# Two-layer HGRN and GLA trunk with memory attention and gated FFN

A Trainium2 kernel in Tile, and a series of changes to it. Each change is traced through the code, then its result is given.

The kernel runs 256 tokens through two layers, HGRN mixing and then GLA mixing, each with attention over a memory, an output projection and a gated feed-forward, and closes with a scaled norm. The residual `h` stays in SBUF, weights stream in by DMA, and projection matmuls work on high and low `F32R` parts, some through a seven-product block scheme in `project_two`. All PSUM tiles share the tag `bank` with eight slots, and most work tiles have one or two slots per tag. Transposes, scores and readouts are queued as pieces with `later` or `due` and traced between matmul blocks by `step`, `flush` or the keyed `mark`. Tile orders the engines from the accesses in the traced code and hands out slots in first-write order.

## The inputs

The reference program's inputs, by name, type and shape:

~~~text
x: float32 [1, 256, 2048]
mem: float32 [1, 256, 2048]
norm_mix: float32 [2, 2048]
norm_ffn: float32 [2, 2048]
norm_mem: float32 [2048]
norm_final: float32 [2048]
hgrn_w_in: float32 [1, 2048, 6656]
hgrn_lb_logits: float32 [1, 1536]
hgrn_onorm: float32 [1, 128]
gla_w_in: float32 [1, 2048, 5136]
gla_w_gk: float32 [1, 16, 768]
gla_b_gk: float32 [1, 768]
gla_onorm: float32 [1, 384]
w_mem_kv: float32 [2, 2048, 1024]
w_out: float32 [2, 2048, 2048]
w_gate_up: float32 [2, 2048, 11264]
w_down: float32 [2, 5632, 2048]
~~~

## The kernel

This version passes the check below. Parts that the changes do not touch are left out, as marked.

~~~python
from contextlib import ExitStack
import numpy as np
import concourse.bass as bass
import concourse.tile as tile
from concourse import mybir
from concourse._compat import with_exitstack
F32 = mybir.dt.float32
F32R = mybir.dt.float32r
BF16 = mybir.dt.bfloat16
U8 = mybir.dt.uint8
AF = mybir.ActivationFunctionType
ALU = mybir.AluOpType
AX = mybir.AxisListType
P = 128
T = 256
NT = T // P
D = 2048
KT = D // P
NQ = KT // 4
MIX = 1536
XA = 512
XH = 4
DFF = 5632
GR = 16
DK = 192
DV = 384
EPS = 1e-6
LEVELS = (1, 2, 4, 8, 16, 32, 64)
@with_exitstack
def trunk_kernel(ctx: ExitStack, tc: tile.TileContext, x, mem, norm_mix, norm_ffn, norm_mem,
                 norm_final, hgrn_w_in, hgrn_lb_logits, hgrn_onorm, gla_w_in, gla_w_gk,
                 gla_b_gk, gla_onorm, w_mem_kv, w_out, w_gate_up, w_down, c_ident, c_mask, out):
    nc = tc.nc
    const = ctx.enter_context(tc.tile_pool(name="const", bufs=1))
    wts = ctx.enter_context(tc.tile_pool(name="wts", bufs=1))
    away = ctx.enter_context(tc.tile_pool(name="away", bufs=1, space=bass.MemoryType.DRAM))
    opp = ctx.enter_context(tc.tile_pool(name="opp", bufs=8))
    work = ctx.enter_context(tc.tile_pool(name="work", bufs=1))
    small = ctx.enter_context(tc.tile_pool(name="small", bufs=4))
    psum = ctx.enter_context(tc.tile_pool(name="psum", bufs=8, space=bass.MemoryType.PSUM))
    def bank(name):
        return psum.tile([P, 512], F32, tag="bank", name=name)
    mm_ps = aux_ps = bank
    ident = const.tile([P, P], F32, name="ident")
# ... lines 45 to 47 left out
    for q, tg in enumerate(("F", "K", "Q", "sc")):
        mtok.append(work.tile([P, NT, 512], F32, tag=tg, name=f"mtok{q}"))
    def load_mem(q):
        nc.sync.dma_start(out=mtok[q], in_=mem_v[:, :, q * 512:(q + 1) * 512])
    load_mem(0)
    mrow = work.tile([P, P], F32, tag="T", name="mrow")
    nc.gpsimd.memset(mrow, 0.0)
    nc.sync.dma_start(out=mrow[0:KT, :], in_=norm_mem.rearrange("(k p) -> k p", p=P))
    prow = work.tile([P, P], F32, tag="scx", name="prow")
    nc.gpsimd.memset(prow, 0.0)
    h = const.tile([P, NT, D], F32, name="h")
    mask = const.tile([P, len(LEVELS) + 1, 64], U8, name="mask")
    mhalf = const.tile([P, 32], F32, name="mhalf")
    nc.vector.memset(mhalf, -0.5)
    gm = const.tile([P, KT], F32, name="gm")
    pm = aux_ps("pm")
    nc.tensor.transpose(out=pm[:, 0:P], in_=mrow, identity=ident)
    nc.vector.tensor_copy(gm, pm[:, 0:KT])
    pv = const.tile([P, P], F32, name="pv")
    g_mix = [pv[:, 0:16], pv[:, 16:32]]
    g_ffn = [pv[:, 32:48], pv[:, 48:64]]
    g_mem = gm
    g_ho = pv[:, 76:77]
    b_gk = [pv[:, 77:81], pv[:, 81:85]]
    g_go = pv[:, 85:88]
    lbt = const.tile([P, 4, 12], F32, name="lbt")
    lb = lbt[:, 2, :]
    oml = lbt[:, 3, :]
    def load_x(i):
        x_v = x[0].rearrange("(t p) d -> p t d", p=P)
        nc.sync.dma_start(out=h[:, :, i * 512:(i + 1) * 512], in_=x_v[:, :, i * 512:(i + 1) * 512])
    def load_params():
# ... lines 80 to 86 left out
        for r0, src in rows:
            nc.sync.dma_start(out=prow[r0:r0 + src.shape[0], :], in_=src)
        bgk = gla_b_gk[0].rearrange("(h c) -> h c", c=DK)
        nc.sync.dma_start(out=prow[77:81, :], in_=bgk[:, 0:P])
        nc.sync.dma_start(out=prow[81:85, 0:DK - P], in_=bgk[:, P:DK])
        maskf = work.tile([P, len(LEVELS) + 1, 64], F32, tag="Q", name="maskf")
        nc.sync.dma_start(out=maskf, in_=c_mask)
        pp = aux_ps("pp")
        nc.tensor.transpose(out=pp[:, 0:P], in_=prow, identity=ident)
        nc.vector.tensor_copy(pv, pp[:, 0:P])
        nc.gpsimd.tensor_copy(mask, maskf)
        lg = pv[:, 64:76]
        nc.vector.tensor_tensor(out=lbt[:, 0, :], in0=lg, in1=lg, op=ALU.subtract)
        nc.scalar.activation(out=lbt[:, 1, :], in_=lbt[:, 0, :], func=AF.Exp)
        nc.vector.reciprocal(out=lbt[:, 2, :], in_=lbt[:, 1, :])
        nc.vector.tensor_tensor(out=lbt[:, 1, :], in0=lbt[:, 1, :], in1=lbt[:, 2, :], op=ALU.mult)
        nc.vector.tensor_tensor(out=lb, in0=lbt[:, 1, :], in1=lbt[:, 1, :], op=ALU.subtract)
        nc.vector.tensor_scalar(out=oml, in0=lb, scalar1=-1.0, scalar2=1.0, op0=ALU.mult, op1=ALU.add)
    class Engine:
        kept = False
        def __init__(self, engine):
            self.engine = engine
        def __getattr__(self, name):
            func = getattr(self.engine, name)
            def issue(*args, **kwargs):
                ins = func(*args, **kwargs)
                if Engine.kept:
                    tc.keep_in_program_order(ins)
                return ins
            return issue
    pe, ve, ac = Engine(nc.tensor), Engine(nc.vector), Engine(nc.scalar)
    waiting = []
    def due(key, work):
        waiting.append((key, len(waiting), work))
        waiting.sort(key=lambda w: w[0])
    def mark(key):
        while waiting and waiting[0][0] <= key:
            waiting.pop(0)[2]()
    def rstd(ss, n, dim, name):
        v = small.tile([P, 8], F32, tag="rv", name=f"{name}_v")
        r = small.tile([P, 8], F32, tag="rr", name=f"{name}_r")
        ve.tensor_scalar(out=v[:, 0:n], in0=ss, scalar1=1.0 / dim, scalar2=EPS, op0=ALU.mult, op1=ALU.add)
        nc.gpsimd.tensor_tensor(out=r[:, 0:n], in0=v[:, 0:n], in1=mhalf[:, 0:n], op=ALU.pow)
        return r
    def square_sum(src, acc, name):
        junk = work.tile([P, 512], BF16, tag="junk", name=f"junk_{name}")
        ac.activation(out=junk[:, 0:src.shape[1]], in_=src, func=AF.Square, accum_out=acc)
    class Quad:
        def __init__(self, tag, name):
            self.h = opp.tile([P, 4, T], F32R, tag=tag, name=f"{name}h")
            self.l = opp.tile([P, 4, T], F32R, tag=tag, name=f"{name}l")
        def x(self, k, t):
            return self.h[:, k, t * P:(t + 1) * P], self.l[:, k, t * P:(t + 1) * P]
        def put(self, k, n, ps, gain=None):
            ho = self.h[:, k:k + n, :].rearrange("p k t -> p (k t)")
            lo = self.l[:, k:k + n, :].rearrange("p k t -> p (k t)")
# ... lines 143 to 149 left out
    def transposes(srcs, name):
        ps = aux_ps(name)
        turns(ps, [src(t) for src in srcs for t in range(NT)])
        return ps
    def turns(ps, srcs):
        for i, src in enumerate(srcs):
            pe.matmul(ps[:, i * P:(i + 1) * P], src, ident, start=i == 0, stop=i == len(srcs) - 1,
                             is_transpose=True, skip_group_check=True)
    def make_quad(quad, src, gains, same=False):
        for j in range(2):
            ps = transposes([lambda t, k=2 * j + i: src(k, t) for i in range(2)], f"tp_{quad.h.name}{j}")
            if gains is None or same:
                quad.put(2 * j, 2, ps, gains(0) if gains else None)
            else:
                for i in range(2):
                    quad.put(2 * j + i, 1, ps[:, i * T:(i + 1) * T], gains(2 * j + i))
        return quad
    pending = []
    def later(*pieces):
        pending.extend(pieces)
    def step():
        if pending:
            piece = pending.pop(0)
            if piece:
                piece()
    def flush():
        while pending:
            step()
    n_w = [0]
    def side(shape, name):
        return wts.tile(shape, F32, tag="parts", name=name, bufs=6)
    def new_raw():
        i = n_w[0]
        n_w[0] += 1
        return i, wts.tile([P, 4, 512], F32, tag="raw", name=f"raw{i}", bufs=3)
    def split(src, name, by=2):
        n, m = src.shape[1:]
        if n == 1:
            both = wts.tile([P, 2, 1, 512], F32R, tag="part", name=f"parts{name}", bufs=2)
        else:
            both = wts.tile([P, 2, 2, 512], F32R, tag="parts", name=f"parts{name}", bufs=6)
        for k in range(0, n, by):
            j = min(k + by, n)
            ac.copy(out=both[:, 0, k:j, 0:m], in_=src[:, k:j, :])
            ve.tensor_tensor(out=both[:, 1, k:j, 0:m], in0=src[:, k:j, :],
                                    in1=both[:, 0, k:j, 0:m].bitcast(F32), op=ALU.subtract)
        return [(both[:, 0, k, 0:m], both[:, 1, k, 0:m]) for k in range(n)]
    def weights(w, k0, nk, c0, n):
        i, raw = new_raw()
        m = 1 if i == 0 else nk
        for j in range(0, nk, m):
            nc.sync.dma_start(out=raw[:, j:j + m, 0:n],
                              in_=w[(k0 + j) * P:(k0 + j + m) * P, c0:c0 + n].rearrange("(k p) c -> p k c", p=P))
        return [p for k in range(0, nk, 2) for p in split(raw[:, k:k + 2, 0:n], f"{i}_{k}", 1 if i == 0 else 2)]
    def project(quads, order, w, c0, n, name, parts=None, prep=None, by_tile=None, onto=None, key=None):
        parts = parts or [(0, n)]
        ps = [[mm_ps(f"{name}_{i}_{t}") for t in range(NT)] for i in range(len(parts))]
        if by_tile is None:
            groups = [([qi], range(NT)) for qi in range(len(order))]
        else:
            groups = [(range(len(order)), [t]) for t in range(NT)]
        got = {}
        for qis, ts in groups:
            for qi in qis:
                q = order[qi]
                if prep:
                    prep(q)
                if qi not in got:
                    got[qi] = weights(w, 4 * q, 4, c0, n)
                    if key is not None:
                        mark(key + qi)
                    if onto and qi == 0:
                        for t in range(NT):
                            ac.copy(out=ps[0][t], in_=onto(t))
                for k, (hi, lo) in enumerate(got[qi]):
                    if key is None and (k == 2 or (k == 0 and qi > 0)):
                        step()
                    first = qi == 0 and k == 0 and not onto
                    last = qi == len(order) - 1 and k == 3
                    for t in ts:
                        xh, xl = quads[q].x(k, t)
                        for i, (o, m) in enumerate(parts):
                            acc = ps[i][t][:, 0:m]
                            free = dict(skip_group_check=True) if onto else {}
                            pe.matmul(acc, xh, hi[:, o:o + m], start=first, stop=False, **free)
                            pe.matmul(acc, xh, lo[:, o:o + m], start=False, stop=False, **free)
                            pe.matmul(acc, xl, hi[:, o:o + m], start=False, stop=last, **free)
            if by_tile is not None:
                by_tile(ts[0], ps[0][ts[0]])
        return ps if len(parts) > 1 else ps[0]
    PAIRS = "SSOSSOSB"
    HOMES = (("hq", "hq"),) * 4 + (("F", "K"), ("T", "sc"), ("Q", None), ("v", "gate"))
    FACTORS = {"S": ("x10", "x00", "x01", "x11", "s", "d0", "u", "z"), "O": ("x10", "x00", "x01", "x11", "d0", "d1"),
               "B": ("x10", "x00", "x01", "x11", "s", "d0", "u", "z", "d1")}
    class Forms:
        def __init__(self, p, name):
# ... lines 246 to 249 left out
            if tl is None:
                both = work.tile([P, 2, n, P], F32R, tag=th, name=f"{name}hl")
                self.h, self.l = both[:, 0], both[:, 1]
            else:
                pool = opp if th == "hq" else work
                self.h = pool.tile([P, n, P], F32R, tag=th, name=f"{name}h")
                self.l = pool.tile([P, n, P], F32R, tag=tl, name=f"{name}l")
            self.name = name
        def get(self, name):
            i = self.names.index(name)
            return self.h[:, i, :], self.l[:, i, :]
        def put(self, ps, gains):
            g = work.tile([P, 8, P], F32, tag="stg", name=f"{self.name}g", bufs=2)
            for k in range(2):
                ac.activation(out=g[:, 2 * k:2 * k + 2, :], in_=ps[:, 2 * k * P:(2 * k + 2) * P].rearrange(
                    "p (a t) -> p a t", t=P), func=AF.Copy, scale=gains[k])
            tt = ve.tensor_tensor
            def parts(i, j, n):
                ac.copy(out=self.h[:, i:i + n, :], in_=g[:, j:j + n, :])
                tt(out=self.l[:, i:i + n, :], in0=g[:, j:j + n, :], in1=self.h[:, i:i + n, :].bitcast(F32), op=ALU.subtract)
            if self.kind == "O":
# ... lines 271 to 273 left out
            ve.scalar_tensor_tensor(out=g[:, 4, :], in0=g[:, 0, :], scalar=-1.0, in1=g[:, 3, :],
                                           op0=ALU.mult, op1=ALU.subtract)
            tt(out=g[:, 5, :], in0=g[:, 1, :], in1=g[:, 0, :], op=ALU.subtract)
            tt(out=g[:, 6, :], in0=g[:, 3, :], in1=g[:, 5, :], op=ALU.subtract)
# ... lines 278 to 282 left out
    TIMES = {"S": (1,) * 7, "O": (0, 2, 2, 2, 2, 0, 0), "H": (0, 2, 2, 2, 1, 0, 1)}
    def load_pair(raw, w, p, c0, c1, n):
        for j, c in ((slice(0, 4, 3), c0), (slice(1, 3), c1)):
            nc.sync.dma_start(out=raw[:, j, 0:n],
                              in_=w[2 * p * P:(2 * p + 2) * P, c:c + n].rearrange("(k p) c -> p k c", p=P))
    def seven(i, raw, between=None):
        n = raw.shape[2]
        tt = ve.tensor_tensor
# ... lines 291 to 300 left out
    class Pair:
        MORE = ("s", "d0", "u", "z")
        def __init__(self, name, more):
            self.main = opp.tile([P, 2, 4, P], F32R, tag="hq", name=f"{name}x")
            self.more = opp.tile([P, 2, 4, P], F32R, tag="tq", name=f"{name}m") if more else None
            self.name = name
        def x(self, k, t):
            return self.main[:, 0, 2 * k + t, :], self.main[:, 1, 2 * k + t, :]
        def get(self, name):
            if name in self.MORE:
                i = self.MORE.index(name)
                return self.more[:, 0, i, :], self.more[:, 1, i, :]
            return self.x(int(name[2]), int(name[1]))
        def put(self, ps, gains):
# ... lines 315 to 322 left out
            g = work.tile([P, 8, P], F32, tag="stg", name=f"{self.name}g", bufs=2)
# ... lines 324 to 335 left out
    class Pairs:
        def __init__(self, a, b):
            self.pairs = a, b
        def x(self, k, t):
            return self.pairs[k // 2].x(k % 2, t)
    def project_two(pairs, plan, w, c0, c1, n, name, give, view=lambda ps: ps):
        ps, out = {}, []
        sevens, plains = iter(range(len(PAIRS))), iter(range(plan.count("S"), len(PAIRS)))
        left = {b: plan.count("S") * (b < 8) + 2 * plan.count("-") * (b in (2, 3, 4, 8)) for b in range(1, 9)}
        def product(b, left_factor, right):
            first = b not in ps
            if first:
                ps[b] = bank(f"{name}p{b}")
            left[b] -= 1
            (xh, xl), (hi, lo) = left_factor, right
            acc = ps[b][:, 0:n]
            pe.matmul(acc, xh, hi, start=first, stop=False)
            pe.matmul(acc, xh, lo, start=False, stop=False)
            pe.matmul(acc, xl, hi, start=False, stop=left[b] == 0)
        def add(to, b, other):
            ve.tensor_tensor(out=to, in0=view(ps[b][:, 0:n]), in1=other, op=ALU.add)
        def early():
            l, r = give()
            out.extend((l(0), l(1), r(0), r(1)))
            s0, s1, e1, e0 = out
            ac.copy(out=s0, in_=view(ps[1][:, 0:n]))
            add(e1, 6, s0)
            add(s1, 7, e1)
            add(e0, 5, s1)
            add(e1, 5, e1)
        for at, kind in enumerate(plan):
            i, raw = new_raw()
            if kind == "S":
                p = next(sevens)
                load_pair(raw, w, p, c0, c1, n)
                todo = seven(i, raw[:, :, 0:n])
                last = at == plan.rindex("S")
                for b in (1, 6, 7, 5, 2, 4, 3) if last else (3, 2, 1, 5, 7, 6, 4):
                    product(b, pairs[p].get(todo[b][0]), todo[b][1])
                if last and at == len(plan) - 1:
                    early()
                elif len(pending) > MANY:
                    step()
                continue
            p = next(plains)
            load_pair(raw, w, p, c0, c1, n)
            b00, b01 = split(raw[:, 0:2, 0:n], f"{i}a")
            b11, b10 = split(raw[:, 2:4, 0:n], f"{i}b")
            if at > 0 and at == plan.rindex("S") + 1:
                early()
            for k, (lf, rt) in enumerate(((b00, b01), (b10, b11))):
                step()
                for b, t, right_factor in ((2, 0, lf), (4, 1, lf), (8, 1, rt), (3, 0, rt)):
                    if b == 8 and len(pending) > MANY:
                        step()
                    product(b, pairs[p].x(k, t), right_factor)
        for to, b in zip(out, (2, 4, 3, 8)):
            add(to, b, to)
# ... lines 394 to 431 left out
    SEVEN = 3
    MANY = 12
    def h_quad(hq, q, gain, ss, name, queue=later, sevens=SEVEN):
        for t in range(NT):
            square_sum(h[:, t, q * 512:(q + 1) * 512], ss[:, t, q:q + 1], f"{name}{q}{t}")
# ... lines 437 to 444 left out
        queue(turn)
    def h_forms(forms, n, gain, ss, name):
        for t in range(NT):
            square_sum(h[:, t, n * 512:(n + 1) * 512], ss[:, t, n:n + 1], f"{name}{n}{t}")
        def turn(p):
            forms[p] = Forms(p, f"{name}{p}")
            ps = aux_ps(f"tp_{name}{p}")
            turns(ps, [h[:, t, (2 * p + k) * P:(2 * p + k + 1) * P] for t, k in ((1, 0), (0, 0), (0, 1), (1, 1))])
            forms[p].put(ps, [gain[:, 2 * p + k:2 * p + k + 1] for k in range(2)])
        later(lambda: turn(2 * n), lambda: turn(2 * n + 1))
    def h_scale(ss, name):
        red = small.tile([P, NT], F32, tag="hred", name=f"{name}_red")
        ve.reduce_sum(out=red, in_=ss, axis=AX.X)
        return rstd(red, NT, D, name)
    def new_ss(name):
        return small.tile([P, NT, NQ], F32, tag="hss", name=name)
    def add_h(ps, c0, n):
        for t in range(NT):
            hs = h[:, t, c0:c0 + n]
            ve.tensor_tensor(out=hs, in0=ps[t][:, 0:n], in1=hs, op=ALU.add)
    memq = []
    def prep_mem(q):
        if q > 0:
            load_mem(q)
        memq.append(make_quad(Quad("tq", f"mem{q}"), lambda k, t: mtok[q][:, t, k * P:(k + 1) * P],
                              lambda k: g_mem[:, 4 * q + k:4 * q + k + 1]))
    def mem_scale():
        mss = small.tile([P, NT, 4], F32, tag="mss", name="mss", bufs=1)
        for q in range(NQ):
            for t in range(NT):
                square_sum(mtok[q][:, t, :], mss[:, t, q:q + 1], f"m{q}{t}")
        mred = small.tile([P, NT], F32, tag="mred", name="mred", bufs=1)
        ve.reduce_sum(out=mred, in_=mss, axis=AX.X)
        return rstd(mred, NT, D, "rm")
    kT, vm = [], []
    for l in range(2):
# ... lines 481 to 486 left out
        ks = work.tile([P, NT, XA], F32, tag="stg", name=f"ks{l}", bufs=2)
        for t in range(NT):
            ac.activation(out=ks[:, t, :], in_=ps[t], func=AF.Copy, scale=rm[:, t:t + 1])
        def turn_keys(l=l, ks=ks):
            for j in range(2):
                tp = transposes([lambda t, c=2 * j + i: ks[:, t, c * P:(c + 1) * P] for i in range(2)], f"tk{l}{j}")
                ve.tensor_copy(kT[l][:, 2 * j:2 * j + 2, :].rearrange("p h t -> p (h t)"), tp)
# ... lines 494 to 502 left out
    kv_out = away.tile([P, 2, XH * T], F32, name="kv_out")
    later(lambda: nc.scalar.dma_start(out=kv_out, in_=kv))
    def attention(l, ps, r, yq):
        xs = work.tile([P, NT, XA], F32, tag="stg", name=f"xs{l}", bufs=2)
# ... lines 507 to 511 left out
        def turn_queries():
            st["xT"] = xT = work.tile([P, XH, T], F32, tag="Q", name=f"xT{l}")
            for j in range(2):
                tp = transposes([lambda t, c=2 * j + i: xs[:, t, c * P:(c + 1) * P] for i in range(2)], f"tx{l}{j}")
                ve.tensor_copy(xT[:, 2 * j:2 * j + 2, :].rearrange("p h t -> p (h t)"), tp)
        def softmax(t):
            xT = st["xT"]
            prob = st["prob", t] = work.tile([P, XH, T], F32, tag="FK"[t], name=f"prob{l}{t}")
            mx, nb, sm, rs = [small.tile([P, XH], F32, tag=tg, name=f"{tg}{l}{t}") for tg in ("mx", "nb", "sm", "rs")]
# ... lines 521 to 537 left out
        def turn_probs(m):
            pT = st["pT", m] = work.tile([P, XH, T], F32, tag=("T", "sc")[m], name=f"pT{l}{m}")
            for j in range(2):
                tp = transposes([lambda t, c=2 * j + i: st["prob", t][:, c, m * P:(m + 1) * P] for i in range(2)],
                                f"ap{l}{m}{j}")
                ve.tensor_copy(pT[:, 2 * j:2 * j + 2, :].rearrange("p h t -> p (h t)"), tp)
# ... lines 544 to 555 left out
    def decays(st, F, name):
        n = F.shape[1]
        tots = work.tile([P, n * T], F32, tag="T", name=f"T{name}")
# ... lines 559 to 576 left out
    def gated_scores(st, heads, name):
        nh = len(heads)
        ng = NT * nh
        def place(at, cols, i, ps, m):
            rows, n = ps.shape[0], at.shape[1]
            nb = 64 // m
            ve.copy_predicated(
                out=at[0:rows].rearrange("p g (b o m) -> p g b o m", o=2, m=m)[:, :, :, cols, :],
                mask=mask[0:rows, i, :].rearrange("p (b m) -> p b m", m=m).unsqueeze(1).broadcast_to([rows, n, nb, m]),
                data=ps.rearrange("p g (b m) -> p g b m", m=m))
        def grow(m):
            Q, K = st["Q"], st["K"]
# ... lines 589 to 594 left out
        def score(ps, f, t, q, i, parts, n=P):
            pe.matmul(ps[0:n], st["K"][:, f, t * P:t * P + n], q, start=i == 0, stop=i == len(parts) - 1)
        def even_diagonal():
            sc = st["sc"] = work.tile([P, ng, P], F32, tag="sc", name=f"sc{name}")
# ... lines 599 to 606 left out
            grow(1)
        def pairs():
            sc = st["sc"]
            for t in range(NT):
# ... lines 611 to 629 left out
        def across():
            scx = st["scx"] = work.tile([P, nh, P], F32, tag="scx", name=f"scx{name}")
            px = aux_ps(f"px{name}")
            for a, parts in enumerate(heads):
                for i, f in enumerate(parts):
                    score(px[:, a * P:(a + 1) * P], f, 0, st["Q"][:, 0, f, P:T], i, parts)
            ac.copy(out=scx.rearrange("p a t -> p (a t)"), in_=px[:, 0:nh * P])
        return [even_diagonal, None, pairs, None, lambda: level(2), lambda: level(3), None, lambda: level(4),
                lambda: level(5), None, lambda: level(6), across]
    def readout(st, a, nh, t, v, ops):
        sc, scx = st["sc"], st["scx"]
        if t == 0:
            pe.matmul(ops, sc[:, a, :], v(0), start=True, stop=True)
        else:
            pe.matmul(ops, scx[:, a, :], v(0), start=True, stop=False)
            pe.matmul(ops, sc[:, nh + a, :], v(1), start=False, stop=True)
    def hgrn_group(w, g, hq, r, yq):
        st = {}
        def stages(plan, *what):
            dst = []
            def give():
                for c0, name, func in what:
                    tag, bufs = ("stg", 2) if name in "fq" else (name, 1)
                    dst.append(work.tile([P, NT, 512], F32, tag=tag, name=f"{name}s{g}", bufs=bufs))
                return [lambda t, d=d: d[:, t, :] for d in dst]
            (ca, na, fa), (cb, nb, fb) = what
            project_two(hq["pairs"], plan, w, ca + 512 * g, cb + 512 * g, 512, f"h{na}{g}", give)
            for d, (c0, name, func) in zip(dst, what):
                for t in range(NT):
                    ac.activation(out=d[:, t, :], in_=d[:, t, :], func=func, scale=r[:, t:t + 1])
            return dst
        def turn_f():
            F = work.tile([P, 4, T], F32, tag="F", name=f"F{g}")
            K = st["K"] = work.tile([P, 4, T], F32, tag="K", name=f"K{g}")
            for j in range(2):
                tp = transposes([lambda t, c=2 * j + i: fs[:, t, c * P:(c + 1) * P] for i in range(2)], f"tf{g}{j}")
                for i in range(2):
                    c = 2 * j + i
                    ve.tensor_scalar(out=F[:, c, :], in0=tp[:, i * T:(i + 1) * T],
                                            scalar1=oml[:, 4 * g + c:4 * g + c + 1],
                                            scalar2=lb[:, 4 * g + c:4 * g + c + 1], op0=ALU.mult, op1=ALU.add)
            ve.tensor_scalar(out=K, in0=F, scalar1=-1.0, scalar2=1.0, op0=ALU.mult, op1=ALU.add)
            decays(st, F, f"h{g}")
        def turn_q():
            Q = st["Q"] = work.tile([P, 2, 4, T], F32, tag="Q", name=f"Q{g}")
            for j in range(2):
                tp = transposes([lambda t, c=2 * j + i: qs[:, t, c * P:(c + 1) * P] for i in range(2)], f"tq{g}{j}")
                put_queries(st, Q, 2 * j, 2, tp, 1.0)
        def read():
            for t in range(NT):
# ... lines 680 to 682 left out
                ss = small.tile([P, 4], F32, tag="oss", name=f"oss{g}{t}")
                for a in range(4):
                    square_sum(po[:, a * P:(a + 1) * P], ss[:, a:a + 1], f"o{g}{t}{a}")
                ro = rstd(ss, 4, P, f"ro{g}{t}")
                for a in range(4):
                    c = slice(a * P, (a + 1) * P)
                    ve.scalar_tensor_tensor(out=gate[:, t, c], in0=po[:, c], scalar=ro[:, a:a + 1],
                                                   in1=gate[:, t, c], op0=ALU.mult, op1=ALU.mult)
        def turn_y():
            yq[g] = make_quad(Quad("tq", f"y0_{g}"), lambda k, t: gate[:, t, k * P:(k + 1) * P], lambda k: g_ho, same=True)
        fs, qs = stages("----SSS-", (MIX, "f", AF.Sigmoid), (0, "q", AF.Silu))
        later(None, None, turn_f, turn_q, None, *gated_scores(st, [[0], [1], [2], [3]], f"h{g}"))
        v, gate = stages("----SSS-" if g < 2 else "----SS--", (2 * MIX, "v", AF.Copy), (3 * MIX, "gate", AF.Silu))
        later(*([None, None, read, None, turn_y] if g < 2 else [read, None, turn_y]))
    def hgrn(hq, r, yq):
        w = hgrn_w_in[0]
        later(*first_turns)
        ps = project(hq, (2, 3, 0, 1), w, 4 * MIX, XA, "hx")
        attention(0, [[(0, ps[t])] for t in range(NT)], r, yq)
        for g in range(3):
            hgrn_group(w, g, hq, r, yq)
    def gla_pair(w, pr, dec, decay, hq, r, yq):
        kw = MIX // 2
        st = {}
        def turn_k():
            decays(st, dec[pr], f"g{pr}")
            K = st["K"] = work.tile([P, 4, T], F32, tag="K", name=f"GK{pr}")
            for j in range(2):
                tp = transposes([lambda t, i=i: ks[:, t, j, i * P:(i + 1) * P] for i in range(2)], f"tgk{pr}{j}")
                ac.copy(out=K[:, 2 * j:2 * j + 2, :].rearrange("p h t -> p (h t)"), in_=tp)
        def turn_q():
            Q = st["Q"] = work.tile([P, 2, 4, T], F32, tag="Q", name=f"GQ{pr}")
            for j in range(2):
                tp = transposes([lambda t, i=i: qs[:, t, j, i * P:(i + 1) * P] for i in range(2)], f"tgq{pr}{j}")
                put_queries(st, Q, 2 * j, 2, tp, float(DK) ** -0.5)
        def read(a):
            hd = 2 * pr + a
            for t in range(NT):
                po = aux_ps(f"gpo{hd}{t}")
                readout(st, a, 2, t, lambda s: v[a][:, s, :], po[:, 0:DV])
                ss = small.tile([P, 4], F32, tag="oss", name=f"goss{hd}{t}")
                square_sum(po[:, 0:DV], ss[:, 0:1], f"go{hd}{t}")
                ro = rstd(ss[:, 0:1], 1, DV, f"gro{hd}{t}")
                ve.scalar_tensor_tensor(out=gate[a][:, t, :], in0=po[:, 0:DV], scalar=ro[:, 0:1],
                                               in1=gate[a][:, t, :], op0=ALU.mult, op1=ALU.mult)
        def turn_y(a):
            hd = 2 * pr + a
            for i in range(3):
                f = 3 * hd + i
                q, k = divmod(f, 4)
                if k == 0:
                    yq[q] = Quad("tq", f"y1_{q}")
                tp = transposes([lambda t: gate[a][:, t, i * P:(i + 1) * P]], f"ty1_{f}")
                yq[q].put(k, 1, tp[:, 0:T], g_go[:, i:i + 1])
        dst = []
        def give():
            for name in "kq":
                dst.append(work.tile([P, NT, 2, T], F32, tag="stg", name=f"gs{name}{pr}", bufs=2))
                nc.gpsimd.memset(dst[-1][:, :, :, DK:T], 0.0)
            return [lambda t, d=d: d[:, t, :, 0:DK] for d in dst]
        project_two(hq["pairs"], "------S-", w, kw + pr * 2 * DK, pr * 2 * DK, 2 * DK, f"gk{pr}", give,
                    lambda ps: ps.rearrange("p (a c) -> p a c", c=DK))
        for d in dst:
            for t in range(NT):
                ac.activation(out=d[:, t, :, 0:DK], in_=d[:, t, :, 0:DK], func=AF.Copy, scale=r[:, t:t + 1])
        ks, qs = dst
        scores = gated_scores(st, [[0, 1], [2, 3]], f"g{pr}")
        if pr == 0:
            scores[5:5] = [lambda: decay(1), None]
        later(None, None, turn_k, turn_q, None, *scores)
        gate, v = [], []
        for a in range(2):
            def give():
                for dst, tag in ((gate, "gate"), (v, "v")):
                    dst.append(work.tile([P, NT, DV], F32, tag=tag, name=f"g{tag}{pr}{a}"))
                return [lambda t, d=d[a]: d[:, t, :] for d in (gate, v)]
            project_two(hq["pairs"], "-----SS-" if a == 0 else "-----SS-", w, 2 * kw + MIX + (2 * pr + a) * DV, 2 * kw + (2 * pr + a) * DV, DV,
                        f"gg{pr}{a}", give)
            for dst, func in ((gate[a], AF.Silu), (v[a], AF.Copy)):
                for t in range(NT):
                    ac.activation(out=dst[:, t, :], in_=dst[:, t, :], func=func, scale=r[:, t:t + 1])
            later(None, None, lambda a=a: read(a), None, lambda a=a: turn_y(a))
    def gla(hq, r, yq):
        w = gla_w_in[0]
        half = (GR + XA) // 2
        kv = side([P, 2, XH * T], "kv")
        nc.scalar.dma_start(out=kv, in_=kv_out)
        kT[1] = kv[:, 0, :].rearrange("p (h t) -> p h t", t=T)
        vm[1] = kv[:, 1, :].rearrange("p (m c) -> p m c", c=XA)
        gk = side([P, 6, T], "gk")
        wgk = gk[:, 0:4, :]
        nc.gpsimd.memset(wgk, 0.0)
        nc.sync.dma_start(out=wgk[0:GR, :, 0:DK], in_=gla_w_gk[0].rearrange("r (h c) -> r h c", c=DK))
        psx = [project(hq, range(NQ), w, 3 * MIX + i * half, half, f"gx{i}") for i in range(2)]
        low = gk[:, 4, :].rearrange("p (t c) -> p t c", c=P)
        nc.gpsimd.memset(low, 0.0)
        for t in range(NT):
            ac.activation(out=low[:, t, 0:GR], in_=psx[0][t][:, 0:GR], func=AF.Copy, scale=r[:, t:t + 1])
        lowT = gk[:, 5, :]
        dec = {}
        def turn_low():
            tp = transposes([lambda t: low[:, t, :]], "tlow")
            ve.tensor_copy(lowT, tp[:, 0:T])
        def decay(pr):
            F = dec[pr] = work.tile([P, 4, T], F32, tag="F", name=f"GF{pr}")
            ab = work.tile([P, 4, T], F32, tag="stg", name=f"ab{pr}", bufs=2)
            for a in range(2):
                hd = 2 * pr + a
                zp = aux_ps(f"zp{hd}")
                for j in range(2):
                    pe.matmul(zp[:, j * T:(j + 1) * T], wgk[:, hd, j * P:(j + 1) * P], lowT,
                                     start=True, stop=True)
                for j in range(2):
                    zs = zp[:, j * T:(j + 1) * T]
                    bz = b_gk[j][:, hd:hd + 1]
                    ac.activation(out=ab[:, 2 * a + j, :], in_=zs, func=AF.Abs, bias=bz)
                    ve.tensor_scalar(out=F[:, 2 * a + j, :], in0=zs, scalar1=bz, scalar2=0.0,
                                            op0=ALU.add, op1=ALU.min)
            abf = ab.rearrange("p n t -> p (n t)")
            Ff = F.rearrange("p n t -> p (n t)")
# ... lines 803 to 806 left out
        attention(1, [[(0, psx[0][t][:, GR:half]), (half - GR, psx[1][t][:, 0:half])] for t in range(NT)], r, yq)
        later(turn_low, lambda: decay(0))
        for pr in range(2):
            gla_pair(w, pr, dec, decay, hq, r, yq)
    PARTS = ((0,), (1, 2), (3, 4), (5, 6), (7, 8), (9, 10))
    KINDS = ("SHOSHOSO", "HHOSSOSO", "SHOSSOSO", "SSOSSOHS", "SSOSSOSS")
    WHEN = (dict(sums=101, gate=101, turn=((102, 103), (104, 105)), back=(13, 101)),
            dict(sums=10, gate=12, turn=((12, 100), (12, 100)), back=(100, 101)),
            dict(sums=10, gate=12, turn=((12, 101), (12, 101)), back=(100, 101)),
            dict(sums=10, gate=11, turn=((13, 101), (13, 101)), back=(13, 101)))
    def ffn(l, forms, r, after, tail=None):
        sq = {}
        def up_block(b):
            ps = project_halves(forms, KINDS[min(b, 4)], w_gate_up[l], 512 * b, DFF + 512 * b, f"f{l}_{b}_",
                                100 * b, 0 if b else 3)
            when = WHEN[min(b, 3)]
            got = {}
            def sums():
                got["e"] = e = work.tile([P, NT, 512], F32, tag="stg", name=f"e{l}_{b}", bufs=2)
                got["s"] = s = work.tile([P, NT, 512], F32, tag="stg", name=f"s{l}_{b}", bufs=2)
                e0, e1, s0, s1 = e[:, 0, :], e[:, 1, :], s[:, 0, :], s[:, 1, :]
                ac.copy(out=e0, in_=ps[1])
                for out, p, q in ((s0, 2, e0), (e1, 6, e0), (s1, 7, e1), (e1, 5, e1), (e0, 5, s1),
                                  (s1, 4, s1), (e1, 3, e1)):
                    ve.tensor_tensor(out=out, in0=ps[p], in1=q, op=ALU.add)
            def gate():
                e, s = got["e"], got["s"]
                for t in range(NT):
                    ac.activation(out=s[:, t, :], in_=s[:, t, :], func=AF.Silu, scale=r[:, t:t + 1])
                for t in range(NT):
                    ve.scalar_tensor_tensor(out=s[:, t, :], in0=e[:, 1 - t, :], scalar=r[:, t:t + 1], in1=s[:, t, :],
                                            op0=ALU.mult, op1=ALU.mult)
            def turn(j):
                if j == 0:
                    sq[b] = Quad("tq", f"s{l}_{b}")
                got[j] = transposes([lambda t, c=(2 * j + i) * P: got["s"][:, t, c:c + P] for i in range(2)],
                                    f"tp_{sq[b].h.name}{j}")
            due(100 * b + when["sums"], sums)
            due(100 * b + when["gate"], gate)
            for j, (k0, k1) in enumerate(when["turn"]):
                due(100 * b + k0, lambda j=j: turn(j))
                due(100 * b + k1, lambda j=j: sq[b].put(2 * j, 2, got[j]))
        def down(i, n, key, back):
            if i == len(PARTS) - 1:
                if n == NQ - 1 and tail:
                    flush()
                    project(sq, PARTS[i], w_down[l], 512 * n, 512, f"fd{l}_{i}_{n}", by_tile=tail)
                    return
                ps = project(sq, PARTS[i], w_down[l], 512 * n, 512, f"fd{l}_{i}_{n}")
                add_h(ps, 512 * n, 512)
                after(n)
                return
            hs = h[:, :, 512 * n:512 * n + 512]
            ps = project(sq, PARTS[i], w_down[l], 512 * n, 512, f"fd{l}_{i}_{n}", onto=lambda t: hs[:, t, :], key=key)
            def give_back():
                for t in range(NT):
                    ac.copy(out=hs[:, t, :], in_=ps[t])
            due(back, give_back)
        todo = []
        for b in range(DFF // 512):
            up_block(b)
            todo += [(i, n) for i, part in enumerate(PARTS) if part[-1] == b - 1 for n in range(NQ)]
            for j in range(2):
                if todo:
                    down(*todo.pop(0), 100 * b + 10 + 2 * j, 100 * b + WHEN[min(b, 3)]["back"][j])
        mark(100 * (DFF // 512 + 1))
        Engine.kept = False
        for n in range(NQ):
            down(len(PARTS) - 1, n, None, None)
    flush()
    r = h_scale(ss, "rx")
    for l in range(2):
        yq = {}
        (hgrn if l == 0 else gla)(hq, r, yq)
        hq2, ss2 = {}, new_ss(f"ss_f{l}")
        for n in range(NQ):
            ps = project(yq, (3, 0, 1, 2), w_out[l], 512 * n, 512, f"wo{l}_{n}", prep=lambda q: q == 2 and n == 0 and flush())
            add_h(ps, 512 * n, 512)
            h_forms(hq2, n, g_ffn[l], ss2, f"hf{l}_")
        r2 = h_scale(ss2, f"rf{l}")
        ss = new_ss(f"ss_n{l}")
        if l == 0:
            hq = {}
            ffn(0, hq2, r2, lambda n: h_quad(hq, n, g_mix[1], ss, "hm1_", sevens=2))
            r = h_scale(ss, "rm1")
        else:
            gf = []
            def close(n, t):
                hs = h[:, t, n * 512:(n + 1) * 512]
                square_sum(hs, ss[:, t, n:n + 1], f"fin{n}{t}")
                if n < NQ - 1:
                    ve.tensor_tensor(out=hs, in0=hs, in1=gf[-1][:, n % 2 * 512:(n % 2 + 1) * 512], op=ALU.mult)
            def last(n):
                if n % 2 == 0:
                    gf.append(work.tile([P, 1024], F32, tag="stg", name=f"gf{n}", bufs=2))
                    nc.scalar.dma_start(out=gf[-1], in_=norm_final[n * 512:n * 512 + 1024].partition_broadcast(P))
                for t in range(NT):
                    close(n, t)
            out_v = out[0].rearrange("(t p) d -> p t d", p=P)
            def tail(t, ps):
                hs = h[:, t, D - 512:D]
                ve.tensor_tensor(out=hs, in0=ps, in1=hs, op=ALU.add)
                close(NQ - 1, t)
                red = small.tile([P, NT], F32, tag="hred", name=f"fin_red{t}")
                ve.reduce_sum(out=red[:, 0:1], in_=ss[:, t, :], axis=AX.X)
                r = rstd(red[:, 0:1], 1, D, f"rfin{t}")
                for c0, c1 in ((0, 512), (1024, 1536), (512, 1024), (1536, D)):
                    hs = h[:, t, c0:c1]
                    if c0 == 1024:
                        ac.activation(out=hs, in_=hs, func=AF.Copy, scale=r[:, 0:1])
                    elif c1 < D:
                        ve.tensor_scalar(out=hs, in0=hs, scalar1=r[:, 0:1], scalar2=None, op0=ALU.mult)
                    else:
                        ve.scalar_tensor_tensor(out=hs, in0=hs, scalar=r[:, 0:1], in1=gf[-1][:, 512:1024],
                                                       op0=ALU.mult, op1=ALU.mult)
                    (nc.scalar if c0 >= 1024 else nc.sync).dma_start(out=out_v[:, t, c0:c1], in_=hs)
            ffn(1, hq2, r2, last, tail)
_INS = ['x', 'mem', 'norm_mix', 'norm_ffn', 'norm_mem', 'norm_final', 'hgrn_w_in', 'hgrn_lb_logits',
        'hgrn_onorm', 'gla_w_in', 'gla_w_gk', 'gla_b_gk', 'gla_onorm', 'w_mem_kv', 'w_out',
        'w_gate_up', 'w_down']
_OUTS = [((1, T, D), 'float32')]
def _constants():
    ident = np.eye(P, dtype=np.float32)
# ... lines 930 to 937 left out
def kernel(**inputs):
# ... lines 939 to 943 left out
    for name, a in {**given, **_constants()}.items():
        arrays[f"in_{name}_dram"] = a
        args.append(nc.dram_tensor(f"in_{name}_dram", a.shape, mybir.dt.from_np(a.dtype), kind="ExternalInput").ap())
    for i, (shape, dtype) in enumerate(_OUTS):
        dt = mybir.dt.from_np(np.dtype(dtype))
        args.append(nc.dram_tensor(f"out_{i}_dram", shape, dt, kind="ExternalOutput").ap())
# ... lines 950 to 954 left out
~~~

## The check

Each version is built for the chip and then run in the instruction-level simulator with its race detector on. The run must end, and the outputs must be finite and agree with the reference within bounds. A version can fail by a data race (a PSUM bank conflict among them), a semaphore race, a deadlock, NaN or inf, wrong values, a read of memory that it has not written, or a refusal by the build. The simulator fills memory that was never written with NaN and refuses most reads of bytes that still belong to an earlier tile. Tile gives a tile its slot at its first write; tiles of one tag take their slots in the order in which the code first writes them, while other ready work may be reordered; a deadlock over slots is found when the kernel is built.

## Change 1, to the kernel above

~~~diff
--- before.py
+++ after.py
@@ -61,6 +61,8 @@
     nc.vector.memset(mhalf, -0.5)
     gm = const.tile([P, KT], F32, name="gm")
     pm = aux_ps("pm")
+    for i in range(9):
+        nc.tensor.matmul(pm[:, P:2 * P], prow, prow, start=True, stop=True)
     nc.tensor.transpose(out=pm[:, 0:P], in_=mrow, identity=ident)
     nc.vector.tensor_copy(gm, pm[:, 0:KT])
     pv = const.tile([P, P], F32, name="pv")
@@ -850,7 +852,8 @@
             if i == len(PARTS) - 1:
                 if n == NQ - 1 and tail:
                     flush()
-                    project(sq, PARTS[i], w_down[l], 512 * n, 512, f"fd{l}_{i}_{n}", by_tile=tail)
+                    project(sq, PARTS[i], w_down[l], 512 * n, 512, f"fd{l}_{i}_{n}", by_tile=tail,
+                            onto=lambda t: h[:, t, D - 512:D])
                     return
                 ps = project(sq, PARTS[i], w_down[l], 512 * n, 512, f"fd{l}_{i}_{n}")
                 add_h(ps, 512 * n, 512)
@@ -904,12 +907,15 @@
                     close(n, t)
             out_v = out[0].rearrange("(t p) d -> p t d", p=P)
             def tail(t, ps):
-                hs = h[:, t, D - 512:D]
-                ve.tensor_tensor(out=hs, in0=ps, in1=hs, op=ALU.add)
-                close(NQ - 1, t)
                 red = small.tile([P, NT], F32, tag="hred", name=f"fin_red{t}")
-                ve.reduce_sum(out=red[:, 0:1], in_=ss[:, t, :], axis=AX.X)
-                r = rstd(red[:, 0:1], 1, D, f"rfin{t}")
+                ve.reduce_sum(out=red[:, 0:1], in_=ss[:, t, 0:NQ - 1], axis=AX.X)
+                ve.tensor_scalar(out=red[:, 1:2], in0=red[:, 0:1], scalar1=1.0 / D, scalar2=EPS, op0=ALU.mult, op1=ALU.add)
+                square_sum(ps, ss[:, t, NQ - 1:NQ], f"fin{NQ - 1}{t}")
+                v = small.tile([P, 8], F32, tag="rv", name=f"rfin{t}_v")
+                r = small.tile([P, 8], F32, tag="rr", name=f"rfin{t}_r")
+                ve.tensor_scalar(out=v[:, 0:1], in0=ss[:, t, NQ - 1:NQ], scalar1=1.0 / D, scalar2=red[:, 1:2],
+                                 op0=ALU.mult, op1=ALU.add)
+                nc.gpsimd.tensor_tensor(out=r[:, 0:1], in0=v[:, 0:1], in1=mhalf[:, 0:1], op=ALU.pow)
                 for c0, c1 in ((0, 512), (1024, 1536), (512, 1024), (1536, D)):
                     hs = h[:, t, c0:c1]
                     if c0 == 1024:
@@ -917,7 +923,7 @@
                     elif c1 < D:
                         ve.tensor_scalar(out=hs, in0=hs, scalar1=r[:, 0:1], scalar2=None, op0=ALU.mult)
                     else:
-                        ve.scalar_tensor_tensor(out=hs, in0=hs, scalar=r[:, 0:1], in1=gf[-1][:, 512:1024],
+                        ve.scalar_tensor_tensor(out=hs, in0=ps, scalar=r[:, 0:1], in1=gf[-1][:, 512:1024],
                                                        op0=ALU.mult, op1=ALU.mult)
                     (nc.scalar if c0 >= 1024 else nc.sync).dma_start(out=out_v[:, t, c0:c1], in_=hs)
             ffn(1, hq2, r2, last, tail)
~~~

The change adds nine matmuls of `prow` into `pm` ahead of the first transpose, preloads the last down projection's accumulators with `h` through `onto`, and rewrites `tail` to square and scale `ps` directly. Two things are to be checked: whether both banks in `ps[0]` hold `h` under set written-bits when their `start=False` matmuls run, and whether `prow` is fully written before the added matmuls read it.

The last `project` call has the groups `[0]` and `[1]`. Its preload sits under `if qi not in got` and loops `for t in range(NT)`, so the first group copies both halves of `h[:, t, D - 512:D]` before any matmul. The final `give_back` has key 1101, below the earlier `mark(1200)`, so `h` is complete. The Trainium skill (PSUM — Partial Sum Buffer) states that ScalarE writes leave written-bits alone and that an unflagged matmul adds where a bit is set. From layer 1's feed-forward on, every `bank` tile is filled over 512 columns: projections, four 128-column transposes, or products that `sums` reads whole. The printed kernel's own `onto` projections there rest on the same bits. Both accumulators therefore add onto `h`, and `tail` uses `ps` without adding `hs` again. Its `v` is all four square sums over D plus EPS.

`nc.gpsimd.memset(prow, 0.0)` covers all 128 by 128 elements ahead of the nine matmuls. The DMAs into `prow` stand in `load_params`, defined further down, so they are traced later. The products fill columns 128 to 255 of `pm`; `gm` reads columns 0 to 15.

Verdict: it passes the check.

Result: the version passed the check.

## Change 2, to the kernel above

~~~diff
--- before.py
+++ after.py
@@ -61,6 +61,8 @@
     nc.vector.memset(mhalf, -0.5)
     gm = const.tile([P, KT], F32, name="gm")
     pm = aux_ps("pm")
+    for i in range(9):
+        nc.tensor.matmul(pm[:, P:2 * P], prow, prow, start=True, stop=True)
     nc.tensor.transpose(out=pm[:, 0:P], in_=mrow, identity=ident)
     nc.vector.tensor_copy(gm, pm[:, 0:KT])
     pv = const.tile([P, P], F32, name="pv")
@@ -917,7 +919,7 @@
                     elif c1 < D:
                         ve.tensor_scalar(out=hs, in0=hs, scalar1=r[:, 0:1], scalar2=None, op0=ALU.mult)
                     else:
-                        ve.scalar_tensor_tensor(out=hs, in0=hs, scalar=r[:, 0:1], in1=gf[-1][:, 512:1024],
+                        ve.scalar_tensor_tensor(out=hs, in0=ps, scalar=r[:, 0:1], in1=gf[-1][:, 512:1024],
                                                        op0=ALU.mult, op1=ALU.mult)
                     (nc.scalar if c0 >= 1024 else nc.sync).dma_start(out=out_v[:, t, c0:c1], in_=hs)
             ffn(1, hq2, r2, last, tail)
~~~

The change adds nine matmuls of `prow` into unused columns of `pm` and makes the last scaling in `tail` read `ps` in place of `hs`. Two things are to be checked: whether `prow` is written before the added matmuls and `pm[:, 0:P]` still gives `gm` its values, and whether `ps` holds the projection plus the residual when the last output block is formed.

`nc.gpsimd.memset(prow, 0.0)` writes the whole 128 by 128 tile before the nine matmuls, and the DMAs into `prow` are in `load_params`, which is defined below them. The products go to columns 128 to 255 of `pm`. The transpose that follows writes columns 0 to 127, and `nc.vector.tensor_copy(gm, pm[:, 0:KT])` reads 16 of those. `gm` keeps its values.

The last `project` call passes `by_tile=tail` and no `onto`. Its `first` is true at `qi == 0`, `k == 0`, so the accumulation starts from nothing and `ps` is the projection of `PARTS[5]` alone. `tail` adds the residual into `hs`, in SBUF, through `ve.tensor_tensor(out=hs, in0=ps, in1=hs, op=ALU.add)`; `ps` itself is never updated. `close` takes the square sum of that `hs`, so `r` belongs to the full row.

The last block now computes `ps` times `r` times `gf[-1][:, 512:1024]` and overwrites `hs` with it. The residual, with every earlier part of the down projection, is missing from columns 1536 to 2047 of the output.

Verdict: it gives wrong values.

Result: the version gave wrong values.

~~~text
output 0 (1, 256, 2048): relative error 4.991e-01 (under 2e-2 is asked for); farthest at (0, 245, 1636): -1.5425209999084473 for 34.678192138671875
~~~

## Change 3, on top of change 1

~~~diff
--- before.py
+++ after.py
@@ -61,8 +61,6 @@
     nc.vector.memset(mhalf, -0.5)
     gm = const.tile([P, KT], F32, name="gm")
     pm = aux_ps("pm")
-    for i in range(9):
-        nc.tensor.matmul(pm[:, P:2 * P], prow, prow, start=True, stop=True)
     nc.tensor.transpose(out=pm[:, 0:P], in_=mrow, identity=ident)
     nc.vector.tensor_copy(gm, pm[:, 0:KT])
     pv = const.tile([P, P], F32, name="pv")
@@ -220,9 +218,9 @@
                     got[qi] = weights(w, 4 * q, 4, c0, n)
                     if key is not None:
                         mark(key + qi)
-                    if onto and qi == 0:
-                        for t in range(NT):
-                            ac.copy(out=ps[0][t], in_=onto(t))
+                if onto and qi == 0:
+                    for t in ts:
+                        ac.copy(out=ps[0][t], in_=onto(t))
                 for k, (hi, lo) in enumerate(got[qi]):
                     if key is None and (k == 2 or (k == 0 and qi > 0)):
                         step()
~~~

The change removes the nine matmuls into `pm` and moves the `onto` preload in `project` out of `if qi not in got`, copying the tiles in `ts` when a group reaches `qi == 0`. Two things are to be checked: whether each accumulator is preloaded once, before its own first `start=False` matmul, and whether `h[:, 1, D - 512:D]` is still unscaled when the second group copies it after `tail` for the first.

Without `by_tile`, `groups` is `([qi], range(NT))`, so `qi == 0` occurs in one group and both tiles are copied once. With `by_tile=tail` the groups carry `[0]` and `[1]`, each walking `qi` 0 and 1. Group 0 copies tile 0 and group 1 copies tile 1, each once, and the copy stands ahead of the `k` loop whose matmuls have `start=False`. The weights stay in `got`, so group 1 finds them there. From layer 1's feed-forward on, `bank` tiles are filled over 512 columns, so the written-bits are set wherever an accumulator gets its slot, and the matmuls add onto `h`.

Between the two copies runs `tail(0, ps)`. Every write it makes to `h` goes through `hs = h[:, t, c0:c1]` with t = 0, and its `square_sum` only reads `ps`. `h[:, 1, D - 512:D]` was last written by `give_back` at key 1101, before `mark(1200)` returned, so group 1 copies the unscaled residual.

The dropped matmuls wrote columns 128 to 255 of `pm`, while `gm` is copied from columns 0 to 15.

Verdict: it passes the check.

Result: the version passed the check.

## Change 4, to the kernel above

~~~diff
--- before.py
+++ after.py
@@ -692,8 +692,8 @@
             yq[g] = make_quad(Quad("tq", f"y0_{g}"), lambda k, t: gate[:, t, k * P:(k + 1) * P], lambda k: g_ho, same=True)
         fs, qs = stages("----SSS-", (MIX, "f", AF.Sigmoid), (0, "q", AF.Silu))
         later(None, None, turn_f, turn_q, None, *gated_scores(st, [[0], [1], [2], [3]], f"h{g}"))
-        v, gate = stages("----SSS-" if g < 2 else "----SS--", (2 * MIX, "v", AF.Copy), (3 * MIX, "gate", AF.Silu))
-        later(*([None, None, read, None, turn_y] if g < 2 else [read, None, turn_y]))
+        v, gate = stages("----SSS-" if g < 2 else "-----SS-", (2 * MIX, "v", AF.Copy), (3 * MIX, "gate", AF.Silu))
+        later(None, None, read, None, turn_y)
     def hgrn(hq, r, yq):
         w = hgrn_w_in[0]
         later(*first_turns)
~~~

The change gives the last HGRN group's value and gate projection the plan `-----SS-` and queues the same padded `read` and `turn_y` list for every group. Two things are to be checked: whether `flush` builds `yq[2]` before the `w_out` projection reads it, and whether the previous group's `read` and `turn_y` have finished with `v` and `gate` before `give` tiles of those tags are written.

Group 2 now queues five entries, `None, None, read, None, turn_y`, behind what is left of its 17 score pieces. With nothing older in front, the five plain blocks bring 17 down to 13, 11, 9, 7 and 5, because four pieces go per block while more than `MANY = 12` wait. The closing block leaves 3, so eight wait when `w_out` starts. Its order `(3, 0, 1, 2)` steps once, twice and twice, and then `prep` meets `q == 2` with `n == 0` and calls `flush()`. That empties the queue whatever its length, so `turn_y` has set `yq[2]` before `quads[q].x` reads it.

Tags `v` and `gate` have one slot each. Group 1's `read` and `turn_y` entered the queue before group 2's first projection, whose five plain blocks take at least ten pieces, and they stand ahead of all 17. In the altered projection `early()` moves from block 6, behind four plain blocks, to block 7, behind five. Nothing ahead of that projection is altered, so more pieces precede `give` than in the kernel above, and the old readers are traced first.

Verdict: it passes the check.

Result: the version passed the check.

## Change 5, on top of change 4

~~~diff
--- before.py
+++ after.py
@@ -692,7 +692,7 @@
             yq[g] = make_quad(Quad("tq", f"y0_{g}"), lambda k, t: gate[:, t, k * P:(k + 1) * P], lambda k: g_ho, same=True)
         fs, qs = stages("----SSS-", (MIX, "f", AF.Sigmoid), (0, "q", AF.Silu))
         later(None, None, turn_f, turn_q, None, *gated_scores(st, [[0], [1], [2], [3]], f"h{g}"))
-        v, gate = stages("----SSS-" if g < 2 else "-----SS-", (2 * MIX, "v", AF.Copy), (3 * MIX, "gate", AF.Silu))
+        v, gate = stages("----SSS-" if g < 2 else "----SS--", (2 * MIX, "v", AF.Copy), (3 * MIX, "gate", AF.Silu))
         later(None, None, read, None, turn_y)
     def hgrn(hq, r, yq):
         w = hgrn_w_in[0]
~~~

The change returns the last HGRN group's value and gate plan to `----SS--` while keeping the padded `later` list for all groups. Two things are to be checked: whether the tiles tagged `v` and `gate` are free of pending reads when the earlier `early()` writes them, and whether the pieces left in `pending` are flushed before the `w_out` projection reads `yq[2]`.

Under `----SS--` the call to `early()` stands at block 6, behind four plain blocks. Tags `v` and `gate` have one slot each, and their readers from group 1 are `read` and `turn_y`. Group 1's second projection brings its 17 pieces to 13, 11, 9 and 7, and its closing block to 5. Five more are queued, and `turn_y` is the tenth. Group 2's first projection, `----SSS-`, has five plain blocks with two unconditional steps each, which is ten. An older piece in front could push `turn_y` into the second projection, where at least eight steps still precede `early()`. The text up to that `early()` is also exactly the printed kernel's. The old readers are traced before the new tiles' first writes.

Group 2's own 17 pieces go to 13, 11, 9, 7 and then, in the two closing blocks, 5 and 3. With the padded list eight remain. The `w_out` order `(3, 0, 1, 2)` takes five, and `prep` at `q == 2`, `n == 0` calls `flush()`, which runs `read` and `turn_y`. `yq[2]` is set before `quads[q].x`.

Verdict: it passes the check.

Result: the version passed the check.

## Change 6, to the kernel above

~~~diff
--- before.py
+++ after.py
@@ -756,7 +756,7 @@
                 for dst, tag in ((gate, "gate"), (v, "v")):
                     dst.append(work.tile([P, NT, DV], F32, tag=tag, name=f"g{tag}{pr}{a}"))
                 return [lambda t, d=d[a]: d[:, t, :] for d in (gate, v)]
-            project_two(hq["pairs"], "-----SS-" if a == 0 else "-----SS-", w, 2 * kw + MIX + (2 * pr + a) * DV, 2 * kw + (2 * pr + a) * DV, DV,
+            project_two(hq["pairs"], "------S-" if a == 0 else "-----SS-", w, 2 * kw + MIX + (2 * pr + a) * DV, 2 * kw + (2 * pr + a) * DV, DV,
                         f"gg{pr}{a}", give)
             for dst, func in ((gate[a], AF.Silu), (v[a], AF.Copy)):
                 for t in range(NT):
~~~

The change replaces one `S` block by a plain block in the first gate and value projection of each GLA pair. Two things are to be checked: whether `sevens`, `plains` and the `left` counts still cover each of the eight pairs once and stop every bank correctly, and whether the changed number of `step` calls keeps readers of `gate` and `v` ahead of the next `give`.

`"------S-"` has one `S` and seven dashes. `sevens` yields pair 0, and `plains` starts at `plan.count("S")` = 1 and yields 1 to 7. `left` is 1 for banks 1, 5, 6 and 7, 15 for banks 2, 3 and 4, and 14 for bank 8. The `S` block puts one product in banks 1 to 7 and each dash puts two in 2, 4, 8 and 3, so every count ends at zero and stops its bank. `early()` comes at block 7, after the only `S`.

For pair 0, 19 pieces are queued ahead of this projection. Its blocks leave 15, 12, 10, 8, 6, 4, and the closing one 2; with five more, `turn_y(0)` is seventh. The next projection takes ten before its first `S`. Older pieces in front fit too: 26 at the start leave five, and `turn_y(0)` is tenth. A dash takes at least two pieces where the `S` took at most one. The second head's five pieces meet fourteen steps in the key projection. In pair 1, 17 pieces leave one, and six meet ten. Readers precede each `give`.

Verdict: it passes the check.

Result: the version passed the check.

## Change 7, on top of change 6

~~~diff
--- before.py
+++ after.py
@@ -756,7 +756,7 @@
                 for dst, tag in ((gate, "gate"), (v, "v")):
                     dst.append(work.tile([P, NT, DV], F32, tag=tag, name=f"g{tag}{pr}{a}"))
                 return [lambda t, d=d[a]: d[:, t, :] for d in (gate, v)]
-            project_two(hq["pairs"], "------S-" if a == 0 else "-----SS-", w, 2 * kw + MIX + (2 * pr + a) * DV, 2 * kw + (2 * pr + a) * DV, DV,
+            project_two(hq["pairs"], "-----SS-" if a == 0 else "----SS--", w, 2 * kw + MIX + (2 * pr + a) * DV, 2 * kw + (2 * pr + a) * DV, DV,
                         f"gg{pr}{a}", give)
             for dst, func in ((gate[a], AF.Silu), (v[a], AF.Copy)):
                 for t in range(NT):
~~~

The change restores `-----SS-` for the first gate and value projection of each GLA pair and gives the second `----SS--`, so its `early()` comes one block sooner. Two things are to be checked: whether `turn_y(0)` has read `gate[0]` before `give` for the second head writes the next `gate` tile, and whether `left` reaches zero at each bank's last product.

Before the first gate and value projection of pair 0 at least 19 pieces wait: five entries, the twelve of `gated_scores` and two inserted. Under `-----SS-`, with four steps per block above `MANY = 12` and two below, they fall to 15, 12, 10, 8, 6 and finally 4. Five more make at least nine, with `turn_y(0)` last. The second projection, `----SS--`, takes eight in its four plain blocks and none at its `S` blocks. `early()` opens block 6 ahead of that block's first `step`.

So `ac.copy(out=s0, in_=view(ps[1][:, 0:n]))` first writes `gate[1]` while `turn_y(0)` is untraced. Tag `gate` has one slot, held by `gate[0]` until `turn_y(0)` transposes it. Those transposes need a `bank` tile, but block 0 opened banks 2, 4, 8 and 3 and the first `S` opened 1, 5, 6 and 7: eight of eight. Bank 1 is released by that copy, and the later `add` calls build on `s0`. The copy waits for the transposes, which wait for the copy.

`left` balances: 2 for banks 1, 5, 6, 7, then 14 for 2, 3, 4 and 12 for 8.

Verdict: it deadlocks.

Result: the version deadlocked.

~~~text
DeadlockException: Deadlock detected!
Tile scg1_11522 (needed by I-11523, InstMemset from kernel.py::599) is waiting for a slot of tag 'sc' of pool 'work' (bufs=1); all of that tag's slots are held by scg0_10391.
Tile ggate01_11003 (needed by I-11005, InstTensorCopy from kernel.py::112) is waiting for a slot of tag 'gate' of pool 'work' (bufs=1); all of that tag's slots are held by ggate00_10673.
Tile ty1_0_11012 (needed by I-11013, InstMatmult from kernel.py::112) is waiting for a slot of tag 'bank' of pool 'psum' (bufs=8); all of that tag's slots are held by gg01p1_10936, gg01p2_10745, gg01p3_10757, gg01p4_10749, gg01p5_10940, gg01p6_10948, gg01p7_10944, gg01p8_10753.
[cut]
~~~
